# Layer-0 expert packing plan: lane-packed jobs for the three preloaded experts, with the first slot group and the token-gather schedule adjusted to match

A Trainium2 kernel in Tile, reviewed for correctness before it was run.

## The reference

~~~python
import math
import jax, jax.numpy as jnp
from jax import lax
import numpy as np
D_MODEL = 1024
BATCH = 1
SEQ = 256
DEPTH = 2
GRID_W = 64
CTX_LEN = 256
HEAD_DIM = 128
FNET_GROUPS = 4
FNET_GROUP_DIM = 64
FNET_WIDTH = FNET_GROUPS * FNET_GROUP_DIM
GQA_Q_HEADS = 6
GQA_KV_HEADS = 2
GQA_GROUP = GQA_Q_HEADS // GQA_KV_HEADS
AB_IN_WIDTH = FNET_WIDTH + (GQA_Q_HEADS + 2 * GQA_KV_HEADS) * HEAD_DIM
AB_OUT_WIDTH = FNET_WIDTH + GQA_Q_HEADS * HEAD_DIM
ROPE_THETA = 10000.0
Q_BLOCK = 128
NA_HEADS = 8
NA_WIDTH = NA_HEADS * HEAD_DIM
NA_KH = 8
NA_KW = 16
NA_ROWS_PER_BLOCK = Q_BLOCK // GRID_W
NEG_INF = -1e30
N_EXPERTS = 64
TOP_K = 8
EXPERT_DIM = 256
SHARED_DIM = 256
ROUTE_SCALE = 2.5
MOE_BLOCK = 128
DN_ALPHA = (2 * DEPTH) ** 0.25
DN_BETA = (8 * DEPTH) ** -0.25
N_EVEN = (DEPTH + 1) // 2
N_ODD = DEPTH // 2
LN_EPS = 1e-6
RMS_EPS = 1e-6
kernel_name = "hybrid_fourier_gqa_natten_moe_deepnorm"
def layer_norm(x, g, b):
    xf = x.astype(jnp.float32)
    mu = xf.mean(-1, keepdims=True)
    xc = xf - mu
    var = (xc * xc).mean(-1, keepdims=True)
    return (xc * lax.rsqrt(var + LN_EPS) * g + b).astype(x.dtype)
def rms_norm(x, g):
    xf = x.astype(jnp.float32)
    return (xf * lax.rsqrt((xf * xf).mean(-1, keepdims=True) + RMS_EPS) * g).astype(x.dtype)
def axial_rope(x):
    n_tok = x.shape[1]
    t = jnp.arange(n_tok)
    half = HEAD_DIM // 2
    nf = half // 2
    inv = ROPE_THETA ** (-(2.0 / half) * jnp.arange(nf, dtype=jnp.float32))
    def rot(v, pos):
        ang = pos.astype(jnp.float32)[:, None] * inv
        cos = jnp.cos(ang)[:, None, :]
        sin = jnp.sin(ang)[:, None, :]
        v1, v2 = v[..., :nf], v[..., nf:]
        return jnp.concatenate([v1 * cos - v2 * sin, v1 * sin + v2 * cos], axis=-1)
    xf = x.astype(jnp.float32)
    out = jnp.concatenate([rot(xf[..., :half], t // GRID_W), rot(xf[..., half:], t % GRID_W)], axis=-1)
    return out.astype(x.dtype)
def gqa_attend(q, k, v):
    s = jnp.einsum("bqkgd,bnkd->bkgqn", q, k).astype(jnp.float32) * HEAD_DIM ** -0.5
    p = jax.nn.softmax(s, axis=-1).astype(v.dtype)
    return jnp.einsum("bkgqn,bnkd->bqkgd", p, v)
def fourier_mix(f, w_fnet):
    bsz, n_tok, _ = f.shape
    fg = f.reshape(bsz, n_tok, FNET_GROUPS, FNET_GROUP_DIM).astype(jnp.float32)
    fr = jnp.fft.fft2(fg, axes=(1, 3), norm="ortho").real.astype(f.dtype)
    return jnp.einsum("blgc,gcd->blgd", fr, w_fnet).reshape(bsz, n_tok, FNET_WIDTH)
def mixer_ab(h_lat, h_ctx, w_in, w_fnet, q_gain, k_gain, w_out, want_ctx):
    bsz, n_lat, _ = h_lat.shape
    n_ctx = h_ctx.shape[1]
    nq = GQA_Q_HEADS * HEAD_DIM
    nkv = GQA_KV_HEADS * HEAD_DIM
    cuts = [FNET_WIDTH, FNET_WIDTH + nq, FNET_WIDTH + nq + nkv]
    f, q, k, v = jnp.split(h_lat @ w_in, cuts, axis=-1)
    q = axial_rope(rms_norm(q.reshape(bsz, n_lat, GQA_Q_HEADS, HEAD_DIM), q_gain))
    k = axial_rope(rms_norm(k.reshape(bsz, n_lat, GQA_KV_HEADS, HEAD_DIM), k_gain))
    v = v.reshape(bsz, n_lat, GQA_KV_HEADS, HEAD_DIM)
    if want_ctx:
        fc, qc, kc, vc = jnp.split(h_ctx @ w_in, cuts, axis=-1)
    else:
        kc, vc = jnp.split(h_ctx @ w_in[:, cuts[1]:], [nkv], axis=-1)
    kc = rms_norm(kc.reshape(bsz, n_ctx, GQA_KV_HEADS, HEAD_DIM), k_gain)
    vc = vc.reshape(bsz, n_ctx, GQA_KV_HEADS, HEAD_DIM)
    k_all = jnp.concatenate([k, kc], axis=1)
    v_all = jnp.concatenate([v, vc], axis=1)
    nb = n_lat // Q_BLOCK
    qb = q.reshape(bsz, nb, Q_BLOCK, GQA_KV_HEADS, GQA_GROUP, HEAD_DIM).swapaxes(0, 1)
    o = lax.map(lambda qi: gqa_attend(qi, k_all, v_all), qb)
    o = o.swapaxes(0, 1).reshape(bsz, n_lat, nq)
    y_lat = jnp.concatenate([fourier_mix(f, w_fnet), o], axis=-1) @ w_out
    if not want_ctx:
        return y_lat, None
    qc = rms_norm(qc.reshape(bsz, n_ctx, GQA_Q_HEADS, HEAD_DIM), q_gain)
    qc = qc.reshape(bsz, n_ctx, GQA_KV_HEADS, GQA_GROUP, HEAD_DIM)
    oc = gqa_attend(qc, kc, vc).reshape(bsz, n_ctx, nq)
    y_ctx = jnp.concatenate([fourier_mix(fc, w_fnet), oc], axis=-1) @ w_out
    return y_lat, y_ctx
def mixer_na(h_lat, h_ctx, w_in, rpb, w_out, want_ctx):
    bsz, n_lat, _ = h_lat.shape
    n_ctx = h_ctx.shape[1]
    rows = n_lat // GRID_W
    kh = min(NA_KH, rows)
    kw = min(NA_KW, GRID_W)
    qr = NA_ROWS_PER_BLOCK
    nbr = min(qr + kh - 1, rows)
    nblk = rows // qr
    scale = HEAD_DIM ** -0.5
    q, k, v = jnp.split(h_lat @ w_in, 3, axis=-1)
    if want_ctx:
        qc, kc, vc = jnp.split(h_ctx @ w_in, 3, axis=-1)
    else:
        kc, vc = jnp.split(h_ctx @ w_in[:, NA_WIDTH:], 2, axis=-1)
    kc = kc.reshape(bsz, n_ctx, NA_HEADS, HEAD_DIM)
    vc = vc.reshape(bsz, n_ctx, NA_HEADS, HEAD_DIM)
    k_grid = k.reshape(bsz, rows, GRID_W, NA_HEADS, HEAD_DIM)
    v_grid = v.reshape(bsz, rows, GRID_W, NA_HEADS, HEAD_DIM)
    q_blocks = q.reshape(bsz, nblk, qr * GRID_W, NA_HEADS, HEAD_DIM).swapaxes(0, 1)
    col = jnp.arange(GRID_W)
    col_start = jnp.clip(col - kw // 2, 0, GRID_W - kw)
    in_col = (col[None, :] >= col_start[:, None]) & (col[None, :] < col_start[:, None] + kw)
    dc = jnp.clip(col[None, :] - col[:, None] + NA_KW - 1, 0, 2 * NA_KW - 2)
    def block(args):
        i, qi = args
        qrow = i * qr + jnp.arange(qr)
        rstart = jnp.clip(qrow - kh // 2, 0, rows - kh)
        bs = jnp.minimum(rstart[0], rows - nbr)
        krow = bs + jnp.arange(nbr)
        kb = lax.dynamic_slice_in_dim(k_grid, bs, nbr, axis=1).reshape(bsz, nbr * GRID_W, NA_HEADS, HEAD_DIM)
        vb = lax.dynamic_slice_in_dim(v_grid, bs, nbr, axis=1).reshape(bsz, nbr * GRID_W, NA_HEADS, HEAD_DIM)
        in_row = (krow[None, :] >= rstart[:, None]) & (krow[None, :] < rstart[:, None] + kh)
        dr = jnp.clip(krow[None, :] - qrow[:, None] + NA_KH - 1, 0, 2 * NA_KH - 2)
        mask = (in_row[:, None, :, None] & in_col[None, :, None, :]).reshape(qr * GRID_W, nbr * GRID_W)
        bias = rpb[:, dr[:, None, :, None], dc[None, :, None, :]].reshape(NA_HEADS, qr * GRID_W, nbr * GRID_W)
        s_loc = jnp.einsum("bqhd,bnhd->bhqn", qi, kb).astype(jnp.float32) * scale + bias.astype(jnp.float32)
        s_loc = jnp.where(mask, s_loc, NEG_INF)
        s_ctx = jnp.einsum("bqhd,bnhd->bhqn", qi, kc).astype(jnp.float32) * scale
        p = jax.nn.softmax(jnp.concatenate([s_loc, s_ctx], axis=-1), axis=-1).astype(vb.dtype)
        n_loc = nbr * GRID_W
        return (jnp.einsum("bhqn,bnhd->bqhd", p[..., :n_loc], vb)
                + jnp.einsum("bhqn,bnhd->bqhd", p[..., n_loc:], vc))
    o = lax.map(block, (jnp.arange(nblk), q_blocks))
    y_lat = o.swapaxes(0, 1).reshape(bsz, n_lat, NA_WIDTH) @ w_out
    if not want_ctx:
        return y_lat, None
    qc = qc.reshape(bsz, n_ctx, NA_HEADS, 1, HEAD_DIM)
    oc = gqa_attend(qc, kc, vc).reshape(bsz, n_ctx, NA_WIDTH)
    return y_lat, oc @ w_out
def moe_ffn(h, w_router, e_bias, w_gate, w_up, w_down, s_gate, s_up, s_down):
    n_tok, d = h.shape
    scores = jax.nn.sigmoid((h @ w_router).astype(jnp.float32))
    _, idx = lax.top_k(scores + e_bias.astype(jnp.float32), TOP_K)
    wts = jnp.take_along_axis(scores, idx, axis=-1)
    wts = wts / wts.sum(-1, keepdims=True) * ROUTE_SCALE
    n_pairs = n_tok * TOP_K
    flat_e = idx.reshape(-1)
    order = jnp.argsort(flat_e)
    sorted_e = flat_e[order]
    sorted_tok = (order // TOP_K).astype(jnp.int32)
    sorted_w = wts.reshape(-1)[order]
    counts = jnp.bincount(flat_e, length=N_EXPERTS)
    padded = (counts + MOE_BLOCK - 1) // MOE_BLOCK * MOE_BLOCK
    pad_end = jnp.cumsum(padded)
    pad_start = pad_end - padded
    grp_start = jnp.cumsum(counts) - counts
    dest = pad_start[sorted_e] + jnp.arange(n_pairs) - grp_start[sorted_e]
    n_blocks = (n_pairs + N_EXPERTS * (MOE_BLOCK - 1)) // MOE_BLOCK + 1
    n_slots = n_blocks * MOE_BLOCK
    slot_tok = jnp.full((n_slots,), n_tok, jnp.int32).at[dest].set(sorted_tok)
    slot_w = jnp.zeros((n_slots,), jnp.float32).at[dest].set(sorted_w)
    block_e = jnp.minimum(jnp.searchsorted(pad_end, jnp.arange(n_blocks) * MOE_BLOCK, side="right"),
                          N_EXPERTS - 1)
    h_pad = jnp.concatenate([h, jnp.zeros((1, d), h.dtype)], axis=0)
    def expert_block(args):
        tok, e = args
        xb = h_pad[tok]
        a = jax.nn.silu(xb @ w_gate[e]) * (xb @ w_up[e])
        return a @ w_down[e]
    yb = lax.map(expert_block, (slot_tok.reshape(n_blocks, MOE_BLOCK), block_e))
    y = yb.reshape(n_slots, d) * slot_w[:, None].astype(h.dtype)
    routed = jnp.zeros((n_tok + 1, d), h.dtype).at[slot_tok].add(y)[:n_tok]
    shared = (jax.nn.silu(h @ s_gate) * (h @ s_up)) @ s_down
    return routed + shared
def setup_inputs(seed: int = 0) -> dict:
    key = jax.random.key(seed)
    ks = iter(jax.random.split(key, 32))
    D = D_MODEL
    def nrm(shape, scale):
        return jax.random.normal(next(ks), shape, jnp.float32) * scale
    return {
        "x": nrm((BATCH, SEQ, D), 1.0),
        "c": nrm((BATCH, D), 1.0),
        "ctx": nrm((BATCH, CTX_LEN, D), 1.0),
        "c_ctx": nrm((D,), 1.0),
        "w_mod": nrm((DEPTH, D, 6 * D), 0.5 * D ** -0.5),
        "b_mod": nrm((DEPTH, 6 * D), 0.02),
        "ln1_g": 1.0 + nrm((DEPTH, D), 0.05),
        "ln1_b": nrm((DEPTH, D), 0.02),
        "ln2_g": 1.0 + nrm((DEPTH, D), 0.05),
        "ln2_b": nrm((DEPTH, D), 0.02),
        "ab_w_in": nrm((N_EVEN, D, AB_IN_WIDTH), D ** -0.5),
        "ab_w_fnet": nrm((N_EVEN, FNET_GROUPS, FNET_GROUP_DIM, FNET_GROUP_DIM), FNET_GROUP_DIM ** -0.5),
        "ab_q_norm": 1.0 + nrm((N_EVEN, HEAD_DIM), 0.05),
        "ab_k_norm": 1.0 + nrm((N_EVEN, HEAD_DIM), 0.05),
        "ab_w_out": nrm((N_EVEN, AB_OUT_WIDTH, D), AB_OUT_WIDTH ** -0.5 * DN_BETA),
        "na_w_in": nrm((N_ODD, D, 3 * NA_WIDTH), D ** -0.5),
        "na_rpb": nrm((N_ODD, NA_HEADS, 2 * NA_KH - 1, 2 * NA_KW - 1), 0.5),
        "na_w_out": nrm((N_ODD, NA_WIDTH, D), NA_WIDTH ** -0.5 * DN_BETA),
        "moe_w_router": nrm((DEPTH, D, N_EXPERTS), D ** -0.5),
        "moe_bias": nrm((DEPTH, N_EXPERTS), 0.01),
        "moe_w_gate": nrm((DEPTH, N_EXPERTS, D, EXPERT_DIM), D ** -0.5),
        "moe_w_up": nrm((DEPTH, N_EXPERTS, D, EXPERT_DIM), D ** -0.5),
        "moe_w_down": nrm((DEPTH, N_EXPERTS, EXPERT_DIM, D), EXPERT_DIM ** -0.5 * DN_BETA),
        "sh_w_gate": nrm((DEPTH, D, SHARED_DIM), D ** -0.5),
        "sh_w_up": nrm((DEPTH, D, SHARED_DIM), D ** -0.5),
        "sh_w_down": nrm((DEPTH, SHARED_DIM, D), SHARED_DIM ** -0.5 * DN_BETA),
    }
def reference(x, c, ctx, c_ctx, w_mod, b_mod, ln1_g, ln1_b, ln2_g, ln2_b,
              ab_w_in, ab_w_fnet, ab_q_norm, ab_k_norm, ab_w_out,
              na_w_in, na_rpb, na_w_out,
              moe_w_router, moe_bias, moe_w_gate, moe_w_up, moe_w_down,
              sh_w_gate, sh_w_up, sh_w_down):
    bsz, n_lat, d = x.shape
    n_ctx = ctx.shape[1]
    for l in range(DEPTH):
        want_ctx = l < DEPTH - 1
        j = l // 2
        mod = jax.nn.silu(c) @ w_mod[l] + b_mod[l]
        mod_c = jax.nn.silu(c_ctx) @ w_mod[l] + b_mod[l]
        sh1, sc1, g1, sh2, sc2, g2 = jnp.split(mod[:, None, :], 6, axis=-1)
        csh1, csc1, cg1, csh2, csc2, cg2 = jnp.split(mod_c, 6, axis=-1)
        h = x * (1.0 + sc1) + sh1
        hc = ctx * (1.0 + csc1) + csh1
        if l % 2 == 0:
            y, yc = mixer_ab(h, hc, ab_w_in[j], ab_w_fnet[j], ab_q_norm[j], ab_k_norm[j], ab_w_out[j], want_ctx)
        else:
            y, yc = mixer_na(h, hc, na_w_in[j], na_rpb[j], na_w_out[j], want_ctx)
        x = layer_norm(DN_ALPHA * x + g1 * y, ln1_g[l], ln1_b[l])
        h2 = (x * (1.0 + sc2) + sh2).reshape(bsz * n_lat, d)
        moe_args = (moe_w_router[l], moe_bias[l], moe_w_gate[l], moe_w_up[l], moe_w_down[l],
                    sh_w_gate[l], sh_w_up[l], sh_w_down[l])
        if want_ctx:
            ctx = layer_norm(DN_ALPHA * ctx + cg1 * yc, ln1_g[l], ln1_b[l])
            hc2 = (ctx * (1.0 + csc2) + csh2).reshape(bsz * n_ctx, d)
            ff = moe_ffn(jnp.concatenate([h2, hc2], axis=0), *moe_args)
            ff_lat = ff[:bsz * n_lat].reshape(bsz, n_lat, d)
            ff_ctx = ff[bsz * n_lat:].reshape(bsz, n_ctx, d)
            ctx = layer_norm(DN_ALPHA * ctx + cg2 * ff_ctx, ln2_g[l], ln2_b[l])
        else:
            ff_lat = moe_ffn(h2, *moe_args).reshape(bsz, n_lat, d)
        x = layer_norm(DN_ALPHA * x + g2 * ff_lat, ln2_g[l], ln2_b[l])
    return x
_drawn_inputs = setup_inputs
def setup_inputs(seed=0):
    import zlib
    import numpy as np
    out = dict(_drawn_inputs(seed))
    spreads = {}
    factors = {'ctx': 3.64, 'ab_q_norm': 8.0, 'ab_k_norm': 8.0, 'na_rpb': 8.0}
    for name, (base, spread) in spreads.items():
        noise = np.random.default_rng([zlib.crc32(name.encode()), seed]).standard_normal(out[name].shape)
        drawn = base * np.exp(spread * noise) if base else spread * noise
        out[name] = __import__('jax').numpy.asarray(drawn.astype(out[name].dtype))
    for name, factor in factors.items():
        out[name] = (out[name] * factor).astype(out[name].dtype)
    return out
~~~

## The kernel before

This version passed the check below.

Parts that the change does not touch are left out, as marked.

~~~python
import math
from contextlib import ExitStack, nullcontext
from itertools import chain
import numpy as np
import concourse.bass as bass
import concourse.tile as tile
from concourse import mybir
from concourse.bass import ds
from concourse._compat import with_exitstack
F32 = mybir.dt.float32
F32R = mybir.dt.float32r
BF = mybir.dt.bfloat16
I32 = mybir.dt.int32
AF = mybir.ActivationFunctionType
OP = mybir.AluOpType
AX = mybir.AxisListType
PSUM = bass.MemoryType.PSUM
DRAM = bass.MemoryType.DRAM
D = 1024
NTOK = 256
HD = 128
NE = 64
NJ = 8
FF = 256
ALPHA = 4.0 ** 0.25
EPS = 1e-6
SCALE = HD ** -0.5
RSCALE = 2.5
FAR = 512.0
MAXB = 96
NK4 = 13
GRP = 2
SG = 8
class Plan:
    def __init__(self, layer):
        self.rank, self.cap, self.jobs = [], [], []
        if layer == 0:
            self.ahead = 3
            by = {}
            d = self.ahead
            for lanes, n in ((5, 2), (4, 6), (3, 22), (2, 29), (1, 2)):
                by[lanes] = list(range(d, d + n))
                d += n
            for e in range(self.ahead):
                self.single(self.col(e, 4))
            for kind in "ptsptpstp5ptsptpstp5ptsptpstp":
                if kind == "5":
                    a, b = self.col(by[5].pop(0), 5), self.col(by[3].pop(0), 3)
                    self.single(a)
                    self.jobs.append([(a, 0, 1, 128), (b, 1, 3, 0)])
                elif kind == "s":
                    self.single(self.col(by[4].pop(0), 4))
                elif kind == "t":
                    a, b, c = self.col(by[3].pop(0), 3), self.col(by[3].pop(0), 3), self.col(by[2].pop(0), 2)
                    self.jobs.append([(a, 0, 3, 0), (b, 3, 1, 0)])
                    self.jobs.append([(b, 0, 2, 32), (c, 2, 2, 0)])
                elif by[1]:
                    self.pack((by[3].pop(0), 3), (by[1].pop(), 1))
                else:
                    self.pair(by[2].pop(0), by[2].pop(0))
        else:
            self.ahead = 4
            self.pair(0, 1)
            self.pair(2, 3)
            two, one = list(range(9, 41)), list(range(41, 64))
            big, three = [4, 5], [6, 7, 8]
            for kind in "ptptspt3ptpt3ptptspt3ptptp":
                if kind == "s":
                    self.single(self.col(big.pop(0), 4))
                elif kind == "3":
                    self.pack((three.pop(), 3), (one.pop(), 1))
                elif kind == "t":
                    self.pack((two.pop(0), 2), (one.pop(), 1), (one.pop(), 1))
                else:
                    self.pair(two.pop(0), two.pop(0))
        assert sorted(self.rank) == list(range(NE))
    def col(self, rank, lanes):
        self.rank.append(rank)
        self.cap.append(32 * lanes)
        return len(self.rank) - 1
    def single(self, c):
        self.jobs.append([(c, 0, 4, 0)])
    def pack(self, *rs):
        lane, job = 0, []
        for r, m in rs:
            job.append((self.col(r, m), lane, m, 0))
            lane += m
        self.jobs.append(job)
    def pair(self, r0, r1):
        self.pack((r0, 2), (r1, 2))
PLANS = [Plan(0), Plan(1)]
NJOB = [len(p.jobs) for p in PLANS]
@with_exitstack
def tile_block(ctx: ExitStack, tc: tile.TileContext, I, out):
    nc = tc.nc
    V, A, G, T, S = nc.vector, nc.scalar, nc.gpsimd, nc.tensor, nc.sync
    const = ctx.enter_context(tc.tile_pool(name="const", bufs=1))
    wp = ctx.enter_context(tc.tile_pool(name="wp", bufs=1))
    keep = ctx.enter_context(tc.tile_pool(name="keep", bufs=1))
    pp = ctx.enter_context(tc.tile_pool(name="pp", bufs=8, space=PSUM))
    dp = ctx.enter_context(tc.tile_pool(name="dp", bufs=1, space=DRAM))
    def bank(dt=F32):
        return pp.tile([128, 512], dt, name="bank", tag="bank")
    def w8(shape, name="w8", dt=F32):
        return wp.tile(shape, dt, name=name, tag="w8", bufs=11)
    def halves(name="half", dt=F32):
        return [w8([128, 4, 512], name, dt) for _ in range(2)]
    def row(w, j):
        return w[j // 4][:, j % 4]
    def two(w, j):
        return w[j // 4][:, j % 4:j % 4 + 2]
    def k4(shape, name="k4", dt=F32):
        return keep.tile(shape, dt, name=name, tag="k4", bufs=NK4)
    def k2(shape, name="k2", dt=F32):
        return keep.tile(shape, dt, name=name, tag="k2", bufs=5)
    def t8(shape, name="t8", dt=F32R):
        return keep.tile(shape, dt, name=name, tag="t8", bufs=4)
# ... lines 118 to 127 left out
    class Stream:
# ... lines 129 to 132 left out
        def tick(self, n=1):
            while n > 0:
                if self.n_work == len(self.items):
                    return
                n -= self.items[self.n_work][0] is not None
                while self.n_load < min(self.n_work + self.ahead, len(self.items)):
                    it_ = self.items[self.n_load]
                    it_[2] = it_[0] and it_[0]()
# ... lines 141 to 154 left out
    head = const.tile([128, 384], F32, name="head")
# ... lines 156 to 159 left out
    accd = [dp.tile([640, D], F32, name=f"accd{k}") for k in range(2)]
# ... lines 161 to 165 left out
    it = const.tile([128, 512], mybir.dt.float16, name="it")
    G.iota(it, pattern=[[1, 512]], base=-int(FAR), channel_multiplier=0, allow_small_or_imprecise_dtypes=True)
    ib = const.tile([128, 160], BF, name="ib")
    G.iota(ib, pattern=[[1, 160]], base=1, channel_multiplier=0, allow_small_or_imprecise_dtypes=True)
    pid = const.tile([128, 1], F32, name="pid")
# ... lines 171 to 173 left out
    ub = const.tile([128, 128], BF, name="ub")
    V.tensor_scalar(ub, dif, 0.0, None, op0=OP.is_gt)
    uinc = const.tile([64, 64], F32, name="uinc")
    V.tensor_scalar(uinc, dif[:64, :64], 0.0, None, op0=OP.is_ge)
    onesb = const.tile([128, 128], BF, name="onesb")
    V.memset(onesb, 1.0)
    onesf = const.tile([128, 128], F32, name="onesf")
    V.memset(onesf, 1.0)
    epst = const.tile([128, 1], F32, name="epst")
    V.memset(epst, EPS)
    warm = const.tile([128, 1], F32, name="warm")
    A.activation(warm, epst, AF.Silu)
    rkc, rko, capr, jmask = [], [], [], []
    for l, pl in enumerate(PLANS):
        r = const.tile([64, 2], F32, name=f"rkc{l}")
# ... lines 189 to 192 left out
    scT = const.tile([128, NJ, 32], F32, name="scT")
# ... lines 194 to 197 left out
    rowsd = dp.tile([2, 80, 128], F32, name="rowsd")
    MODROW = {"g1": 0, "B2": 16, "A2": 32, "g2": 48, "lg": 64, "lb": 72}
    acol, bcol = {}, {}
    raw = []
    lnc = const.tile([128, 2, NJ], F32, name="lnc")
    par = []
    for l in range(2):
        raw.append(const.tile([128, 7, 2, NJ], F32, name=f"raw{l}"))
        par.append(const.tile([128, 8 + 2 * l, NJ], F32, name=f"par{l}"))
# ... lines 207 to 235 left out
    def mod_affine(l, hs=slice(0, NJ)):
        if l not in acol:
            acol[l] = const.tile([128, 2, NJ], F32, name=f"acol{l}")
            bcol[l] = const.tile([128, 2, NJ], F32, name=f"bcol{l}")
# ... lines 240 to 244 left out
        if l:
            tb = const.tile([128, 2, NJ], F32, name=f"tb{l}")
# ... lines 247 to 294 left out
    def modrow(l, nm, s):
        o = MODROW[nm] + (8 * s if nm in ("g1", "B2", "A2", "g2") else 0)
        return rows(rowsd[l, o:o + 8].rearrange("j p -> (j p)"), 128)
    def spread(col):
        r = k4([128, D], "spread")
        for n in range(2):
            p = bank()
            for k in range(4):
                T.transpose(p[:, k * 128:k * 128 + 128], col[:, 4 * n + k:4 * n + k + 1].to_broadcast([128, 128]), ident)
            A.copy(r[:, n * 512:n * 512 + 512], p)
        return r
    def make_hT(l):
# ... lines 307 to 312 left out
        def scale(j):
            p = ps.pop(j)
            f = k2([128, 512], "hTf")
            A.activation(f[:, :256], p[:, :256], AF.Identity, bias=bcol[l][:, 0, j:j + 1], scale=acol[l][:, 0, j:j + 1])
# ... lines 317 to 345 left out
    class Stats:
        def __init__(self, pool, n, bufs=1):
            self.mv = pool.tile([128, n, 2], F32, name="mv", tag=f"mv{n}", bufs=bufs)
            self.rs = pool.tile([128, 3, n], F32, name="rs", tag=f"rs{n}", bufs=bufs)
            self.pool, self.n = pool, n
        def of(self, xs, root=False):
            for t, x in enumerate(xs):
                st = self.pool.tile([128, 2, 6], F32, name="st", tag="st", bufs=2)
# ... lines 354 to 369 left out
    def softmax(p, nk, mixp, scale, bias=None):
# ... lines 371 to 373 left out
        mx = mixp.tile([128, 4], F32, name="mx", tag="mx", bufs=6)
# ... lines 375 to 397 left out
    def project(w, out_mm, tick, n=4, eng=V, nxt=None, within=None):
        ps = [bank() for _ in range(n)]
        for jj in range(0, NJ, 2):
            prefetch(w, jj, eng)
            wh, wl = ready_parts.pop((id(w), jj))
            if nxt:
                if jj + 2 < NJ:
# ... lines 405 to 425 left out
    def w_out_load(mp, wo, n, q):
        w = mp.tile([128, 2, 512], F32, name="wos", tag="wos", bufs=3)
# ... lines 428 to 434 left out
    def mixer_ab(mp, st):
        W = I["ab_w_in"][0].rearrange("(j p) n -> p j n", p=128)
# ... lines 437 to 447 left out
        def mod_quarter(k):
            p = bank()
            for h_, w in enumerate(wm.pop(k)):
                mod_mm(p, w.rearrange("p j s n -> p j (s n)"), range(4 * h_, 4 * h_ + 4))
            m = k2([128, 512], "mods")
# ... lines 453 to 466 left out
        gn = mp.tile([128, 2, 128], F32, name="gn")
# ... lines 468 to 486 left out
        def heads(x, s, q, h0):
# ... lines 488 to 490 left out
            rr = mp.tile([128, 3, 4], F32, name="rr", tag="rr", bufs=6)
# ... lines 492 to 562 left out
        def attend(h, s, t, ps):
# ... lines 564 to 566 left out
            PT = PTs[0]
# ... lines 568 to 579 left out
        def attention(extra):
            sms, late = {}, None
            for i in range(len(units) + 3):
# ... lines 583 to 590 left out
                if 2 <= i < len(units) + 2:
                    late = attend(*units[i - 2], sms.pop(i - 2))
                if i >= 2 and i % 3 != 1:
                    st.tick()
# ... lines 595 to 663 left out
        def out_split(k):
            w_out_split(wo, k // 4, k % 4, wl_.pop(k))
            if k + 3 < 8:
                out_load(k + 3)
# ... lines 668 to 675 left out
    def preload_na():
        W = I["na_w_in"][0].rearrange("(j p) n -> p j n", p=128)
# ... lines 678 to 689 left out
    def mods_na():
        m = na.pop("mod")
        for s in range(2):
            mod_slice(1, 4 + s, m[s])
        mod_flush()
    def mixer_na(mp):
        load = na.pop("load")
        na[2], na[4], na[1] = load(2), load(4), load(1)
        st = Stream(2)
        mod_stream(st, 1, range(6, 12), mod_rows,
                   lambda shape: mp.tile(shape, F32, name="mh", tag="mh", bufs=2))
# ... lines 701 to 737 left out
        def attend(n, hh, t, ps):
            PT = k4([128, 4, 128], "PT")
# ... lines 740 to 747 left out
        def attention(units):
            sms, late = {}, None
            for i in range(len(units) + 3):
# ... lines 751 to 756 left out
                if 2 <= i < len(units) + 2:
                    late = attend(*units[i - 2], sms.pop(i - 2))
                yield
        for jj in range(2):
# ... lines 761 to 808 left out
        def out_of(t, mp, mid):
# ... lines 810 to 825 left out
            if t:
                for c_ in (kv, qT, bt, yT, wo):
                    c_.clear()
            return pos_.pop(t)
        return out_of
    def norm_h2(l, t, ps, rw_, mp):
# ... lines 832 to 862 left out
    h2d = dp.tile([512, D], F32, name="h2d")
    xd = dp.tile([512, D], F32, name="xd")
    def moe(l, out_of, nt, mp, pre=lambda: None, post=lambda: None):
        n2 = nt * 128
        pl = PLANS[l]
        NS = pl.ahead
# ... lines 869 to 883 left out
        def expert_dn(c, e):
# ... lines 885 to 887 left out
            wd = [k4([128, D], "dn"), mp.tile([128, D], F32, name="dnx")]
# ... lines 889 to 892 left out
        def experts(cs):
# ... lines 894 to 900 left out
            for c, e in zip(new, es):
                have[c][1] = early.pop(c, None) or expert_dn(c, e)
        cst = mp.tile([128, 2, NE], F32, name="cst")
        S.dma_start(cst, I[f"cols{l}"])
        jm = mp.tile([128, NJOB[l], 3], F32, name="jm")
# ... lines 906 to 908 left out
        rb = mp.tile([128, NE], F32, name="rb")
# ... lines 910 to 916 left out
        M = mp.tile([128, nt, NE], BF, name="M")
        wT = k2([64, 4, 128], "wT")
        h2T = []
        def route(t, hp):
# ... lines 921 to 929 left out
            sg = mp.tile([128, NE], F32, name="sg", tag="sg", bufs=2)
            A.activation(sg, p[:, :NE], AF.Sigmoid)
            se = mp.tile([128, NE], F32, name="se", tag="se")
            V.tensor_add(se, sg, rb)
            t8_ = mp.tile([128, 8], F32, name="t8_", tag="t8_", bufs=2)
            V.max(out=t8_, in_=se)
            mr = mp.tile([128, NE], F32, name="mr", tag="mr")
            V.match_replace(out=mr, in_to_replace=t8_, in_values=se, imm_value=-1e30)
            V.tensor_tensor(M[:, t], mr, se, op=OP.not_equal)
            ss = mp.tile([128, 2], F32, name="ss", tag="ss", bufs=2)
            V.scalar_tensor_tensor(sg, sg, 1.0, M[:, t], op0=OP.mult, op1=OP.mult, accum_out=ss[:, 0:1])
            V.reciprocal(ss[:, 1:2], ss[:, 0:1])
            V.tensor_scalar(sg, sg, ss[:, 1:2], RSCALE, op0=OP.mult, op1=OP.mult)
            V.tensor_copy(ws0[:, t], sg[:, :NS])
            sgs[t] = sg
            yield
        def route_T(t):
            p = bank()
            T.transpose(p[:NE, :128], sgs.pop(t), ident)
            A.copy(wT[:, t], p[:NE, :128])
        sgs = {}
        rk = mp.tile([64, 8], F32, name="rk")
        ordi = mp.tile([1, 64], I32, name="ordi")
        wt = mp.tile([128, nt, NE + 2, 5], BF, name="wt")
        pos = mp.tile([128, nt, NE], F32, name="pos")
        ws0 = mp.tile([128, nt, NS], F32, name="ws0")
        G.memset(wt, 0.0)
        for t in range(nt):
            V.tensor_copy(wt[:, t, :NE, 3], pid.to_broadcast([128, NE]))
            G.memset(wt[:, t, :NE, 4], t * 128.0 - FAR)
        def running(dst, m, lo=0, hi=NE):
            p = bank()
            for t in range(nt):
                o = p[:, t * NE + lo:t * NE + hi]
                for u in range(t):
                    T.matmul(o, onesb, m[:, u, lo:hi], start=u == 0, stop=False)
                T.matmul(o, ub, m[:, t, lo:hi], start=t == 0, stop=True)
            V.scalar_tensor_tensor(dst[:, :, lo:hi], p[:, :nt * NE].rearrange("p (t e) -> p t e", t=nt)[:, :, lo:hi],
                                   1.0, m[:, :, lo:hi], op0=OP.add, op1=OP.mult)
        def weight_parts(w, lo, hi):
            for k in range(3):
                V.tensor_copy(wt[:, :, lo:hi, k], w)
                if k < 2:
                    V.tensor_sub(w, w, wt[:, :, lo:hi, k])
        def ranks():
            running(pos, M, 0, NS)
            p = bank()
            for t in range(nt):
                T.matmul(p[:NE, 0:1], M[:, t], onesb[:, 0:1], start=t == 0, stop=t == nt - 1)
            V.scalar_tensor_tensor(rk[:, 0:1], p[:NE, 0:1], rkc[l][:, 0:1], rkc[l][:, 1:2], op0=OP.mult, op1=OP.add)
            route_T(nt - 1)
            weight_parts(ws0, 0, NS)
            yield
            p = bank()
            T.transpose(p[:NE, :NE], rk[:, 0:1].to_broadcast([64, 64]), ident[:64, :64])
            perm = mp.tile([64, 64], F32, name="perm")
            V.tensor_scalar(perm, p[:NE, :NE], rk[:, 0:1], None, op0=OP.is_gt)
            V.reduce_sum(rk[:, 1:2], perm, axis=AX.X)
            V.tensor_scalar(perm, cst[:64, 0], rk[:, 1:2], None, op0=OP.is_equal)
            yield
            p = bank()
            T.matmul(p[0:1, 0:64], pid[:64], perm, start=True, stop=True)
            T.matmul(p[:64, 64:65], perm, pid[:64], start=True, stop=True)
            V.tensor_copy(ordi, p[0:1, 0:64])
            V.tensor_copy(rk[:, 2:3], p[:64, 64:65])
            wr = k2([128, nt, NE], "wr")
            p = bank()
            for t in range(nt):
                T.matmul(p[:, t * NE:t * NE + NE], wT[:, t], perm, start=True, stop=True)
            V.tensor_copy(wr, p[:, :nt * NE].rearrange("p (t e) -> p t e", t=nt))
            V.tensor_scalar(M, wr, 0.0, None, op0=OP.is_gt)
            yield
            running(pos, M, NS, NE)
            weight_parts(wr[:, :, NS:], NS, NE)
            yield
        jobs = pl.jobs
        njob = len(jobs)
        wsl = mp.tile([128, njob], F32, name="wsl")
        tok = mp.tile([128, njob], F32, name="tok")
        idx = mp.tile([128, njob], I32, name="idx")
        sent = range(3, njob - 4, 2) if l == 0 else ()
        idx2 = mp.tile([96, njob], I32, name="idx2")
        def token_index(i_, t_, e_):
            V.tensor_scalar(e_, t_, 0.0, pid[:t_.shape[0]], op0=OP.is_equal, op1=OP.mult)
            V.scalar_tensor_tensor(i_, t_, FAR, e_, op0=OP.add, op1=OP.add)
        def slot_info(sl, w_, t_, i_):
            V.reduce_sum(w_, sl[:, :, 0:3], axis=AX.X)
            V.tensor_add(t_, sl[:, :, 3], sl[:, :, 4])
            if l:
                V.tensor_scalar(i_, t_, FAR, None, op0=OP.add)
            else:
                token_index(i_, t_, sl[:, :, 0])
        n0 = max(j for j in range(njob) if jobs[j][0][0] < NS) + 1
        group = [0, n0, n0 + 4] + list(range(n0 + 4 + SG, njob, SG)) + [njob]
        def all_slots():
            for j0, j1 in zip(group, group[1:]):
                yield from slots(j0, j1)
                ready[0] = j1
                yield
        def slots(j0, j1):
            n = j1 - j0
            p = bank()
            ohs = {}
            def marks(j):
                ohs[j] = []
                for t in range(nt):
                    oh = mp.tile([128, 128], BF, name="oh", tag="oh", bufs=2 * nt)
                    for c, lane, m, off in jobs[j]:
                        V.tensor_scalar(oh[:, 32 * lane:32 * (lane + m)], ib[:, off:off + 32 * m], pos[:, t, c:c + 1],
                                        None, op0=OP.is_equal)
                    ohs[j].append(oh)
            def second(j):
                c, lane, m, off = jobs[j][1]
                for t, oh in enumerate(ohs[j]):
                    T.matmul(p[:32 * m, 256 + 2 * (j - j0):258 + 2 * (j - j0)], oh[:, 32 * lane:32 * (lane + m)],
                             wt[:, t, c, 3:5], start=t == 0, stop=t == nt - 1)
            def second_index(j):
                m = jobs[j][1][2]
                tk = mp.tile([96, 2], F32, name="tk2", tag="tk2", bufs=2)[:32 * m]
                V.tensor_copy(tk, p[:32 * m, 256 + 2 * (j - j0):258 + 2 * (j - j0)])
                V.tensor_add(tk[:, 0:1], tk[:, 0:1], tk[:, 1:2])
                token_index(idx2[:32 * m, j:j + 1], tk[:, 0:1], tk[:, 1:2])
            marks(j0)
            for j in range(j0, j1):
                if j + 1 < j1:
                    marks(j + 1)
                yield
                c0 = min(sg_[0] for sg_ in jobs[j])
                if j in sent and len(jobs[j]) > 1:
                    second(j)
                for t, oh in enumerate(ohs.pop(j)):
                    T.matmul(p[:, (j - j0) * 15:(j - j0) * 15 + 15], oh, wt[:, t, c0:c0 + 3, :],
                             start=t == 0, stop=t == nt - 1)
            sm = mp.tile([128, SG, 5, 3], F32, name="sm", tag="sm", bufs=1)
            sl = mp.tile([128, SG, 5], F32, name="sl", tag="sl", bufs=1)
            V.tensor_mul(sm[:, :n], p[:, :n * 15].rearrange("p (j c k) -> p j k c", c=3, k=5),
                         jm[:, j0:j1, None, :].to_broadcast([128, n, 5, 3]))
            V.reduce_sum(sl[:, :n], sm[:, :n], axis=AX.X)
            slot_info(sl[:, :n], wsl[:, j0:j1], tok[:, j0:j1], idx[:, j0:j1])
            for j in range(j0, j1):
                if j in sent and len(jobs[j]) > 1:
                    second_index(j)
        def act(p, w):
            a = mp.tile([128, FF], F32, name="a", tag="k1", bufs=4)
            s = mp.tile([128, FF], F32, name="s", tag="k1", bufs=4)
            order["act"] = A.activation(s, p[:, :FF], AF.Silu)
            V.scalar_tensor_tensor(a, s, w, p[:, FF:], op0=OP.mult, op1=OP.mult)
            return a
        def act_sigmoid(p):
            a = mp.tile([128, FF], F32, name="a", tag="k1", bufs=4)
            s = mp.tile([128, FF], F32, name="s", tag="k1", bufs=4)
            A.activation(s, p[:, :FF], AF.Sigmoid)
            V.tensor_mul(s, s, p[:, :FF])
            V.tensor_mul(a, s, p[:, FF:])
            return a
        def act_T(a, passes):
            pt = bank()
            for j in range(2):
                T.transpose(pt[:, j * 128:j * 128 + 128], a.rearrange("s (p j) -> s j p", j=2)[:, j], ident)
            src = pt[:, :256].rearrange("p (j s) -> p j s", j=2)
            if passes == 4:
                aT = mp.tile([128, 2, 128], F32, name="aT", tag="k1", bufs=4)
                A.copy(aT, src)
                return aT
            hl = [mp.tile([128, 2, 128], F32R, name="aT" + n, tag="k1", bufs=4) for n in "hl"]
# ... lines 1095 to 1142 left out
        def gate_up3(x, w):
            p = bank()
            for jj in range(0, NJ, 2):
                wh, wl = gu_parts(w, jj)
                for j in range(2):
                    J = jj + j
# ... lines 1149 to 1173 left out
        if l == 0:
            xgs = [k4([128, D], f"xg{i}") for i in range(2)]
            for x in xgs:
                V.memset(x, 0.0)
        def both(xs, j0, xT):
# ... lines 1179 to 1202 left out
        def add_g2(t, r, p):
            V.tensor_add(xt[t][:, r], xt[t][:, r], p)
        def gather(x, idx_col):
            G.indirect_dma_start(out=x, out_offset=None, in_=h2d[:n2, :],
                                 in_offset=bass.IndirectOffsetOnAxis(ap=idx_col, axis=0),
# ... lines 1208 to 1225 left out
        def gather_mm(j0):
            two = range(j0, min(j0 + 2, njob))
            oh = k2([128, nt, 2, 128], "ohr", F32R)
            for t in range(nt):
                for j in two:
                    for c, lane, m, off in jobs[j]:
                        V.tensor_scalar(oh[:, t, j - j0, 32 * lane:32 * (lane + m)], ib[:, off:off + 32 * m],
                                        pos[:, t, c:c + 1], None, op0=OP.is_equal)
# ... lines 1234 to 1262 left out
        def send(j, ps):
            y = t8([128, D], "yd", F32)
            A.copy(y[:, :512], ps[0])
            V.tensor_copy(y[:, 512:], ps[1])
            for k, (c, lane, m, off) in enumerate(jobs[j]):
                i_ = (idx2 if k else idx)[:32 * m, j:j + 1]
                G.indirect_dma_start(out=accd[k][:, :], out_offset=bass.IndirectOffsetOnAxis(ap=i_, axis=0),
                                     in_=y[32 * lane:32 * (lane + m)], in_offset=None, compute_op=OP.add)
# ... lines 1271 to 1286 left out
        opos = mp.tile([128, nt, NE], F32, name="opos")
        nbk = mp.tile([1, 1], I32, name="nbk")
        blk = mp.tile([1, 2, MAXB], I32, name="blk")
        nbase = mp.tile([128, MAXB], F32, name="nbase")
        def overflow():
            OV = M
# ... lines 1293 to 1298 left out
            tm = mp.tile([64, 4], F32, name="tm")
# ... lines 1300 to 1327 left out
        def last_job(j, sc, g2, add_x):
            segs = jobs[j]
            es = [ds(S.value_load(ordi[0:1, sg_[0]:sg_[0] + 1], min_val=0, max_val=NE - 1), 1) for sg_ in segs]
            wgu = [[], []]
# ... lines 1332 to 1335 left out
            for n in range(2):
                r = slice(n * 512, n * 512 + 512)
                for e, w in zip(es, wd):
                    S.dma_start(w[:, :, r], I["moe_w_down"][l, e].rearrange("o (p j) n -> p (o j) n", j=2)[:, :, r])
            xT = xs.pop(j)
            ss = tokens(tok[:, j:j + 1])
            def two_pieces():
# ... lines 1343 to 1354 left out
        def overflow_blocks():
            n_blk = nc.values_load(nbk[0:1, 0:1], min_val=0, max_val=MAXB)
            with tc.For_i(0, n_blk) as i:
                ecol = mp.tile([1, 2], I32, name="ecol", tag="ecol")
# ... lines 1359 to 1362 left out
                pc = mp.tile([128, nt], F32, name="pc", tag="pc")
                V.tensor_scalar(pc, opos[:, :, r].rearrange("p t o -> p (t o)"), nbase[:, ds(i, 1)], None,
                                op0=OP.subtract)
                wc = mp.tile([128, nt, 5], BF, name="wc", tag="wc")
                V.tensor_copy(wc, wt[:, :, r, :].rearrange("p t o k -> p t (o k)"))
                p = bank()
                for t in range(nt):
                    oh = mp.tile([128, 128], BF, name="oh", tag="oh", bufs=2 * nt)
                    V.tensor_scalar(oh, ib[:, :128], pc[:, t:t + 1], None, op0=OP.is_equal)
                    T.matmul(p[:, :5], oh, wc[:, t, :], start=t == 0, stop=t == nt - 1)
                w1 = mp.tile([128, 1], F32, name="w1", tag="w1")
                t1 = mp.tile([128, 1], F32, name="tk1", tag="tk1")
                i1 = mp.tile([128, 1], I32, name="i1", tag="i1")
                sl1 = mp.tile([128, 1, 5], F32, name="sl1", tag="sl1")
# ... lines 1377 to 1379 left out
                V.memset(x1, 0.0)
                gather(x1, i1)
                tr = slots_T(x1, 4)
                xT = next(tr)
# ... lines 1384 to 1389 left out
        passes = []
        for sg_ in jobs:
            passes.append(3 if l == 0 and len(sg_) == 1 and len(passes) > 2 else 4)
        grp, sc = [], iter(())
        over = overflow()
        LA = 3 if l == 0 else 2
        with tc.manual_schedule(engines={mybir.EngineType.SP, mybir.EngineType.PE}):
# ... lines 1397 to 1404 left out
            def route_step(t):
                if t not in routes:
                    routes[t] = route(t, hps.pop(t))
                next(routes[t])
            lag = 2 if l == 0 else 1
            if l == 0:
                xt.append(load_x(0))
            for t in range(nt):
# ... lines 1413 to 1415 left out
                if t == nt - 1:
                    for c in range(1, NS) if l else range(1):
                        static(c)
                hps[t], affine = norm_h2(l, t, ps, rw_, mp)
# ... lines 1420 to 1423 left out
            if l == 0:
                for c in range(1, NS):
                    static(c)
            shs = [shared_expert(t) for t in range(nt)]
# ... lines 1428 to 1433 left out
            def slots_until(j):
                while ready[0] < min(j, njob):
                    next(more)
            xs = {}
            if l == 0:
# ... lines 1439 to 1451 left out
                sh_step(1, 2)
                slots_until(n0)
                affine()
                for j in range(2):
                    gather(xgs[j], idx[:, j:j + 1])
                next(rank)
                sh_step(3, 3)
                next(rank)
                sh_step(2)
                tr = slots_T(xgs[0], passes[0])
                xs[0] = next(tr)
                for _ in tr:
                    pass
                next(rank)
                sh_step(3)
            else:
                sh_step(0, 0)
                route_step(1)
                sh_step(0)
                route_step(1)
                route_T(0)
                sh_step(0)
                next(rank)
                sh_step(1)
                slots_until(n0)
                gm = gather_mm(0)
                affine()
                both(xs, 0, next(gm))
                next(gm)
                next(rank)
                for _ in gm:
                    pass
                next(rank)
                for c in range(NS, NS + 2):
                    early[c] = expert_dn(c, ds(S.value_load(ordi[0:1, c:c + 1], min_val=0, max_val=NE - 1), 1))
            for j in range(njob - l):
                segs = jobs[j]
                n_grp = 1 if sent and 2 < j < njob - 4 else GRP
                n_piece = -(-2 * nt // GRP)
                experts([sg_[0] for sg_ in segs])
                if j == njob - 1:
                    g2s = [modrow(l, "g2", s) for s in range(nt // 2)]
                    for t in range(nt):
                        xt[t] = k4([128, D], f"xr{t}")
                        S.dma_start(xt[t], xd[t * 128:t * 128 + 128, :])
                ws = [have[sg_[0]] for sg_ in segs]
                if l and j % 2 == 0 and 0 < j < njob - 2:
                    gm = gather_mm(j + 2)
                    both(xs, j + 2, next(gm))
                xT = xs.pop(j)
                if l and j == njob - 2:
                    next(gm, None)
                    g2s = [spread(raw[l][:, 5, 0])]
                if j == njob - 1:
                    for _ in sc:
                        pass
                    pre()
                p = pre_p.pop(j, None) or (gate_up3(xT, ws[0]) if passes[j] == 3 else gate_up(xT, ws, segs))
                if l and j == 0:
                    pre_p[1] = gate_up(xs[1], [have[sg_[0]] for sg_ in jobs[1]], jobs[1])
                a = act(p, wsl[:, j:j + 1])
                if j == njob - 1:
                    root_table()
                    add[0] = fold(g2s)
                if l:
                    if j == 0:
                        next(rank)
                        sh_step(1)
                        slots_until(3)
                        gm = gather_mm(2)
                        both(xs, 2, next(gm))
                        for _ in gm:
                            pass
                        experts((NS, NS + 1))
                        pre_p[2] = gate_up(xs[2], [have[sg_[0]] for sg_ in jobs[2]], jobs[2])
                        sh_step(1, 1)
                    next(gm, None)
                else:
                    if j + 2 < njob:
                        gather(xgs[j % 2], idx[:, j + 2:j + 3])
                    if j + 1 < njob:
                        tr = slots_T(xgs[(j + 1) % 2], passes[j + 1])
                        xs[j + 1] = next(tr)
                        next(tr)
                for _ in range(n_piece // 2):
                    next(sc, None)
                aT = act_T(a, passes[j])
                if l == 0:
                    next(tr, None)
                if l == 0 and j == 0:
                    sh_step(3)
                for _ in range(n_piece - n_piece // 2):
                    next(sc, None)
                ps = down3(aT, ws[0]) if passes[j] == 3 else down(aT, ws, segs)
                if j == 0:
                    for _ in rank:
                        pass
                next(more, None)
                next(more, None)
                slots_until(j + 1 + LA)
                if j >= n0 + 2:
                    next(over, None)
                if l and j == njob - 2:
                    for _ in sc:
                        pass
                    add_x = add[0] = fold(g2s)
                if j in sent:
                    send(j, ps)
                else:
                    grp.append(place(ps, tok[:, j:j + 1]))
                if sent and 0 <= j - (njob - 5) < nt:
                    fetch(j - (njob - 5))
                if len(grp) >= n_grp or j >= njob - 2:
                    for _ in sc:
                        pass
                    sc, grp = scatter(grp), []
            if l:
                last_job(njob - 1, sc, g2s[0], add_x)
                stats()
            else:
                for k, _ in enumerate(sc):
                    if k == 3:
                        stats()
            if l:
                after.extend(spread(lnc[:, k]) for k in range(2))
            post()
        overflow_blocks()
        return x_stats, after
    g2c = []
    def fold_ctx():
        for t in (2, 3):
            V.tensor_mul(acc[t], acc[t], g2c[0])
            V.tensor_add(xt[t], xt[t], acc[t])
        g2c.clear()
    def normalize(st, xs):
        for t, x in enumerate(xs):
            mu, rs = st[t]
            V.tensor_scalar(x, x, mu, rs, op0=OP.subtract, op1=OP.mult)
    def ln2_affine0():
        lg, lb = rows(I["ln2_g"][0], 128), rows(I["ln2_b"][0], 128)
        yield
        for t in range(2):
            V.tensor_mul(xt[t], xt[t], lg)
            yield
            V.tensor_add(xt[t], xt[t], lb)
            yield
    def finish1(st, lg, lb):
        def part(t, r):
            mu, rs = st[t]
            x = xt[t][:, r]
            V.scalar_tensor_tensor(x, x, mu, lg[:, r], op0=OP.subtract, op1=OP.mult)
            return V.scalar_tensor_tensor(x, x, rs, lb[:, r], op0=OP.mult, op1=OP.add)
        nm = const.tile([128, 1], F32, name="nm1")
        mu, rs = st[1]
        x = xt[1][:, 512:]
        V.tensor_scalar(nm, mu, rs, -1.0, op0=OP.mult, op1=OP.mult)
        A.activation(x, x, AF.Identity, bias=nm, scale=rs)
        G.tensor_mul(x, x, lg[:, 512:])
        G.tensor_add(x, x, lb[:, 512:])
        with tc.issue_after(part(0, slice(0, D)).ins):
            S.dma_start(out[0, 0:128, :], xt[0])
            part(1, slice(0, 512))
        S.dma_start(out[0, 128:256, :], xt[1])
    st = Stream(3)
    xt = []
    mix0 = ExitStack()
    mp = mix0.enter_context(tc.tile_pool(name="mix0", bufs=1))
# ... lines 1619 to 1632 left out
    with tc.tile_pool(name="moe0", bufs=1) as mp:
        normalize(moe(0, out0, 4, mp, preload_na, mods_na)[0], xt[:2])
    with tc.tile_pool(name="mix1", bufs=1) as mp:
        with tc.manual_schedule(engines={mybir.EngineType.SP, mybir.EngineType.PE}):
            out1 = mixer_na(mp)
    with tc.tile_pool(name="moe1", bufs=1) as mp:
        st, lgb = moe(1, out1, 2, mp)
        finish1(st, *lgb)
def _shape_constants():
    c = {}
    for l, pl in enumerate(PLANS):
# ... lines 1644 to 1646 left out
        c[f"cols{l}"] = cols
        m = np.zeros((128, len(pl.jobs), 3), np.float32)
        for j, segs in enumerate(pl.jobs):
            c0 = min(s[0] for s in segs)
            for col, lane, n, _ in segs:
                m[32 * lane:32 * (lane + n), j, col - c0] = 1.0
        c[f"jmask{l}"] = m
    half, nf = HD // 2, HD // 4
# ... lines 1655 to 1691 left out
_INS = ["x", "ctx", "w_mod", "ln2_g", "ln2_b", "ab_w_in", "ab_w_fnet",
        "ab_q_norm", "ab_k_norm", "ab_w_out", "na_w_in", "na_w_out", "moe_w_router", "moe_bias", "moe_w_gate",
        "moe_w_up", "moe_w_down", "sh_w_gate", "sh_w_up", "sh_w_down"]
def kernel(**inputs):
# ... lines 1696 to 1703 left out
    for n, a in host.items():
        arrays[f"in_{n}_dram"] = a
        I[n] = nc.dram_tensor(f"in_{n}_dram", a.shape, mybir.dt.from_np(a.dtype), kind="ExternalInput").ap()
    out = nc.dram_tensor("out_0_dram", (1, NTOK, D), F32, kind="ExternalOutput").ap()
# ... lines 1708 to 1712 left out
~~~

## The change

The change shortens layer 0's expert phase by one job. The three preloaded experts get three 32-row lanes each instead of four, and they are packed with the first ranked three-lane column into three full jobs. The third job now depends on the ranking, so the first slot group covers only the jobs made wholly of preloaded experts. The gather for job 2 moves to the end of iteration 0, after its slot indices exist.

~~~diff
--- before.py
+++ after.py
@@ -37,14 +37,16 @@
         if layer == 0:
             self.ahead = 3
             by = {}
             d = self.ahead
-            for lanes, n in ((5, 2), (4, 6), (3, 22), (2, 29), (1, 2)):
+            for lanes, n in ((5, 2), (4, 6), (3, 22), (2, 28), (1, 3)):
                 by[lanes] = list(range(d, d + n))
                 d += n
             for e in range(self.ahead):
-                self.single(self.col(e, 4))
-            for kind in "ptsptpstp5ptsptpstp5ptsptpstp":
+                self.col(e, 3)
+            a = self.col(by[3].pop(0), 3)
+            self.jobs += [[(0, 0, 3, 0), (1, 3, 1, 0)], [(1, 0, 2, 32), (2, 2, 2, 0)], [(2, 0, 1, 64), (a, 1, 3, 0)]]
+            for kind in "ptsptpstp5ptsptpstp5ptsptpspp":
                 if kind == "5":
                     a, b = self.col(by[5].pop(0), 5), self.col(by[3].pop(0), 3)
                     self.single(a)
                     self.jobs.append([(a, 0, 1, 128), (b, 1, 3, 0)])
@@ -1018,9 +1020,9 @@
             if l:
                 V.tensor_scalar(i_, t_, FAR, None, op0=OP.add)
             else:
                 token_index(i_, t_, sl[:, :, 0])
-        n0 = max(j for j in range(njob) if jobs[j][0][0] < NS) + 1
+        n0 = min(j for j in range(njob) if jobs[j][-1][0] >= NS)
         group = [0, n0, n0 + 4] + list(range(n0 + 4 + SG, njob, SG)) + [njob]
         def all_slots():
             for j0, j1 in zip(group, group[1:]):
                 yield from slots(j0, j1)
@@ -1526,9 +1528,9 @@
                         pre_p[2] = gate_up(xs[2], [have[sg_[0]] for sg_ in jobs[2]], jobs[2])
                         sh_step(1, 1)
                     next(gm, None)
                 else:
-                    if j + 2 < njob:
+                    if 0 < j < njob - 2:
                         gather(xgs[j % 2], idx[:, j + 2:j + 3])
                     if j + 1 < njob:
                         tr = slots_T(xgs[(j + 1) % 2], passes[j + 1])
                         xs[j + 1] = next(tr)
@@ -1548,8 +1550,10 @@
                         pass
                 next(more, None)
                 next(more, None)
                 slots_until(j + 1 + LA)
+                if l == j == 0:
+                    gather(xgs[0], idx[:, 2:3])
                 if j >= n0 + 2:
                     next(over, None)
                 if l and j == njob - 2:
                     for _ in sc:
~~~

## The check

The check is the build for the chip, then a run in the instruction-level simulator with its race detector on. The run must end, and the outputs must be finite and agree with the reference within bounds. The ways it can end:

A. it passes
B. a data race: two accesses to the same memory (SBUF, PSUM or DRAM) that nothing orders, a PSUM bank conflict among them
C. a semaphore race: a wait that different increments can meet, or an increment or clear that is not ordered with a wait and can change what the wait sees
D. deadlock or hang: instructions wait on each other for ever, whether the build finds the cycle, the simulator stops, or the run times out
E. NaN or inf turns up in an output or on the way
F. wrong values: finite, but they differ from the reference by more than the check allows
G. a read of memory that was never written or still holds another tile's data, or an access out of bounds
H. the build refuses the kernel: no space, an operand or instruction that the hardware rules do not allow, or a check of the builder such as low-precision accumulation
I. the chip stops the program with an error

## The review, before the run

**Plan bookkeeping.** Layer 0 now holds 3 + 2 + 6 + 22 + 28 + 3 = 64 ranks. The string "ptsptpstp5ptsptpstp5ptsptpspp" has 13 p, 8 t, 6 s and 2 "5".
- Three-lane ranks: 1 (`a`) + 16 + 2 + 3 = 22.
- Two-lane ranks: 8 + 20 = 28.
- One-lane ranks: 3.

Every list empties exactly, so `assert sorted(self.rank) == list(range(NE))` holds. `njob` goes from 43 to 42. `NJOB`, the `jmask` constants and the `[.., njob]` tiles all derive from the plan.

**Lanes and offsets.** Expert 0 takes positions 1–96. Expert 1 takes 1–32 and then 33–96. Expert 2 takes 1–64 and then 65–96. There is no gap or overlap, and `cap` is 96. The largest offset read from `ib` is still 160. The lane shapes 3+1, 2+2 and 1+3 already occur in the "t" and "5" jobs. Columns within a job stay adjacent, so the window `wt[:, t, c0:c0 + 3, :]` with `jm` selects correctly. Job 1 reads column 3 before ranking; it holds memset zeros and token constants, and the mask removes it.

**First group.** `n0 = min(j ... jobs[j][-1][0] >= NS)` gives 2 in layer 0, because job 2 ends in column 3. It also gives 2 in layer 1, the same as before. Groups become 0,2,6,14,22,30,38,42, and none exceeds `SG` = 8. `slots_until(n0)` stops at the yield after `ready[0] = j1`, so group 1 does not start before ranking. Ranking is drained by `for _ in rank` in iteration 0, ahead of `next(more, None)`.

**Gathers.** The two initial gathers use idx columns 0 and 1, both in group 0. In iteration 0 the in-loop gather is skipped. `slots_until(4)` then completes group [2,6), and `gather(xgs[0], idx[:, 2:3])` follows. `xgs[0]` was fully read by job 0's transposes before the loop. Iteration 1 gathers column 3 into `xgs[1]` and transposes `xgs[0]` for job 2. For later j, the previous `slots_until(j + LA)` covers column j + 2. `0 < j < njob - 2` equals the old bound for j ≥ 1, so each job is gathered exactly once.

**Accumulating sends.** `sent` is still 3..37, odd. Every first segment starts at lane 0 and every second has at most 3 lanes, which fits `idx2` of 96 rows. `fetch(0)` now falls in iteration 37, directly after `send(37)` in program order. The DRAM tile `accd` makes the fetch wait for that accumulate. SP stalls there, but `send(37)` needs only weights that SP loaded earlier, so no cycle forms. Fetches run at 37..40, all before `fold` at 41.

**Tail.** Jobs 38 and 39 form a pair, and 40 and 41 scatter alone. That is the old 39–42 pattern shifted by one. `over` still gets 38 steps (j = 4..41).

**Weight slots.** Job 0 now needs experts 0 and 1 at once. Each expert appears to take at most 3 `w8` tiles of 11. Even with 3 more for the shared expert, experts 0 and 1 fit in 9.

**Numerics and overflow.** `passes` stays 4 for jobs 0–2, since they have two segments. More than 96 tokens on experts 0–2 would go to the overflow blocks, which use `cap`.

**Least trust.** `expert_dn` has a path using `mp.tile([128, D], F32, name="dnx")`, a single slot whose condition is not shown. If two of the preloaded experts used it, job 0 or 1 would now need both at once and stall. The slot budget suggests at most one does. Next in doubt is the overflow path, if a preloaded expert exceeds 96 tokens.

A 0.81, B 0.02, C 0.01, D 0.06, E 0.01, F 0.05, G 0.02, H 0.02, I 0.00

Forecast: A

## The result

The version passed the check. It also gave the right result on a Trainium2 chip.

## An earlier try

An earlier version of this change read memory that it had not written, or went out of bounds:

~~~text
RuntimeError: Attempt to read data for sbuf tensor idx_1825 (id: 259) accessed memory that's potentially conflicting with
  - wos_1421 (line 429, id: 190)
~~~

From that version to this one:

~~~diff
--- before.py
+++ after.py
@@ -1523,19 +1523,19 @@
                         gm = gather_mm(2)
                         both(xs, 2, next(gm))
                         for _ in gm:
                             pass
                         experts((NS, NS + 1))
                         pre_p[2] = gate_up(xs[2], [have[sg_[0]] for sg_ in jobs[2]], jobs[2])
                         sh_step(1, 1)
                     next(gm, None)
                 else:
-                    if j + 2 < njob:
+                    if 0 < j < njob - 2:
                         gather(xgs[j % 2], idx[:, j + 2:j + 3])
                     if j + 1 < njob:
                         tr = slots_T(xgs[(j + 1) % 2], passes[j + 1])
                         xs[j + 1] = next(tr)
                         next(tr)
                 for _ in range(n_piece // 2):
                     next(sc, None)
                 aT = act_T(a, passes[j])
                 if l == 0:
@@ -1545,18 +1545,20 @@
                 for _ in range(n_piece - n_piece // 2):
                     next(sc, None)
                 ps = down3(aT, ws[0]) if passes[j] == 3 else down(aT, ws, segs)
                 if j == 0:
                     for _ in rank:
                         pass
                 next(more, None)
                 next(more, None)
                 slots_until(j + 1 + LA)
+                if l == j == 0:
+                    gather(xgs[0], idx[:, 2:3])
                 if j >= n0 + 2:
                     next(over, None)
                 if l and j == njob - 2:
                     for _ in sc:
                         pass
                     add_x = add[0] = fold(g2s)
                 if j in sent:
                     send(j, ps)
                 else:
~~~

## Which parts matter

Each of these was run through the same check:

- the change without its part at lines 41 to 41 (from `for lanes, n in ((5, 2), (4, 6), (3, 22), (2, 29), (1, 2)):`) of the kernel before: was refused by the build ("IndexError: pop from empty list /   line 93, in <module>: PLANS = [Plan(0), Plan(1)] /   line 62, in __init__: self.pair(by[2].pop(0), by[2].pop(0))")
- the change without its part at lines 45 to 46 (from `self.single(self.col(e, 4))`) of the kernel before: was refused by the build ("IndexError: pop from empty list /   line 91, in <module>: PLANS = [Plan(0), Plan(1)] /   line 54, in __init__: a, b, c = self.col(by[3].pop(0), 3), self.col(by[3].pop(0), 3), self.col(by[2].pop(0), 2)")
- the change without its part at lines 1022 to 1022 (from `n0 = max(j for j in range(njob) if jobs[j][0][0] < NS) + 1`) of the kernel before: read memory that it had not written, or went out of bounds ("RuntimeError: Attempt to read data for sbuf tensor pos_1812 (id: 255) accessed memory that's potentially conflicting with /   - wos_1474 (line 429, id: 196)")

## Why

**What the change makes new.** Job 2 is now `(2, 0, 1, 64), (a, 1, 3, 0)`. The value `a` is column 3, the first column whose expert is found by ranking. Jobs 0 to 2 used to hold only preloaded columns, so their slot data could be built before ranking. Job 2's data no longer can, and two reads had to move.

**The read of `pos` column 3.**
- `running(pos, M, 0, NS)` writes only columns 0 to 2. Columns from 3 on are written by `running(pos, M, NS, NE)`, the last working step of `ranks()`.
- The first slot group is built by `slots_until(n0)`, and three `next(rank)` calls follow it in the text.
- The new `n0 = min(j for j in range(njob) if jobs[j][-1][0] >= NS)` tests the last segment's column. Jobs 0 and 1 end in columns 1 and 2, and job 2 ends in column 3, so `n0` is 2.
- `marks(j + 1)` looks one job ahead, but `if j + 1 < j1` keeps it inside the group.
- The old formula tests the first segment. Job 2 starts with column 2, so it gives 3, and `marks(2)` reads `pos[:, t, 3:4]` too early.
- The run that kept the old formula failed there: "Attempt to read data for sbuf tensor pos_1812", on bytes conflicting with `wos_1474`.

**The read of `idx` column 2.**
- Column 2 is now written when group [2, 6) ends, through `slot_info(..., idx[:, j0:j1])`.
- In trip 0 that happens at `slots_until(j + 1 + LA)`, that is `slots_until(4)`, after `for _ in rank`. The gather `gather(xgs[0], idx[:, 2:3])` comes after it.
- The earlier try kept `if j + 2 < njob`, so trip 0 gathered with column 2 before the group was built. It failed with "sbuf tensor idx_1825", conflicting with `wos_1421`. The new guard and the late gather are the whole difference.
- With the new guard but no late gather, `xgs[0]` would still hold job 0's rows when trip 1 transposes it for job 2. That would give finite, wrong values (not run).
- For later trips, `slots_until` in trip j − 1 reaches j + 3, so column j + 2 is ready. `j < njob - 2` is the old upper bound.

**The buffer that is refilled.** Job 0's transposes of `xgs[0]` are issued before the loop, by the `for _ in tr` after `xs[0] = next(tr)`. The late gather follows them in code order, so the scheduler has the earlier reads to order it against.

**The early window on `wt`.** Job 1's window `wt[:, t, c0:c0 + 3, :]` includes column 3 before its weights exist. `G.memset(wt, 0.0)` makes those values finite, so the zero in `jm` removes them. Without the memset, the window would read memory that `wt` had not written, which the zero in `jm` does not excuse (not run).

**The plan counts.** The ranks sum to 3 + 2 + 6 + 22 + 28 + 3 = 64.
- With the old counts (29 two-lane, 2 one-lane), two of the 13 "p" jobs pack and 11 pair. They take 22 two-lane ranks and the eight "t" entries take 8. That is 30 out of 29, and the run stopped in `self.pair(by[2].pop(0), by[2].pop(0))`.
- With the old first jobs and the old string, nine "t" entries, two "5" and three packs need 23 three-lane ranks out of 22. That run stopped in the "t" branch.

**What the evidence does not settle.** No run shows whether any of experts 0 to 2 exceeded the new capacity of 96, so it is open whether the overflow blocks did work for them. The weight slots for holding experts 0 and 1 together are mostly in lines left out. The pass shows that this schedule completes, not how much room is left. Nothing shown measures the time saved.

## On a chip

The chip run is reported as right, so correctness on those inputs is covered; speed, and inputs that push a preloaded expert past 96 tokens, are not shown. The Trainium skill's page "DMA: Bandwidth & Descriptors" says a write that lands between an accumulating DMA's read and its write of the same bytes is lost, so the adds into `accd` need their ordering on every run.

## The review in hindsight

The forecast was right, and two steps decided it. The first was the evaluation of `n0` by each job's last segment, with the check that group 1 does not start before ranking: "`slots_until(n0)` stops at the yield after `ready[0] = j1`". The second was the order in trip 0: "`slots_until(4)` then completes group [2,6), and `gather(xgs[0], idx[:, 2:3])` follows". The run with the old `n0` and the earlier try failed at exactly these two reads. The count of ranks (22 three-lane, 28 two-lane, 3 one-lane) also agrees with both refused builds.

The review put its least trust in the `dnx` tile and the overflow path, whose code is mostly left out, and no run shows trouble in either. The failed runs bear on `pos` column 3 and `idx` column 2, which the review had closed with correct numbers. It did not work out what the old `n0` formula would have given, which is 3, though that shows why the line had to change.

## What to carry to other kernels

When a packed unit mixes early data with late data, a test for "ready early" must cover the part that is ready latest (here the last segment, since columns ascend within a job), not just the first; here the first-segment test let `marks(2)` read `pos` column 3 before it was written. When a group boundary moves earlier, list each consumer that reads ahead by a fixed distance, such as the gather of column j + 2, and place it against the step that now writes that column. When a read-ahead is removed from one trip, find where its buffer is refilled instead.
